# A change to a kernel

A Trainium2 kernel in raw Bass. Each change is traced through the code before it is run; then its result is given, and at the end why.

## The inputs

From the reference program:

~~~python
D_MODEL = 1024
BATCH = 1
SEQ = 256
DEPTH = 2
CHUNK = 64
N_A_LAYERS = DEPTH // 2
N_B_LAYERS = DEPTH - N_A_LAYERS
SSM_EXPAND = 2
D_INNER = SSM_EXPAND * D_MODEL
SSM_HEAD_DIM = 64
SSM_HEADS = D_INNER // SSM_HEAD_DIM
SSM_GROUPS = 8
SSM_HEADS_PER_GROUP = SSM_HEADS // SSM_GROUPS
D_STATE = 128
D_CONV = 4
CONV_DIM = D_INNER + 2 * SSM_GROUPS * D_STATE
D_IN_PROJ = 2 * D_INNER + 2 * SSM_GROUPS * D_STATE + SSM_HEADS
DT_MIN = 1e-3
DT_MAX = 1e-1
SB_HEADS = 16
SB_HEAD_DIM = D_MODEL // SB_HEADS
SB_WIDTH = SB_HEADS * SB_HEAD_DIM
Q_BLOCK = 128
D_FF = 4 * D_MODEL
DEEPNORM_ALPHA = (2 * DEPTH) ** 0.25
DEEPNORM_BETA = (8 * DEPTH) ** -0.25
LN_EPS = 1e-5
RMS_EPS = 1e-5
DEPTH_2 = 1
H_A = 8
HD_A = 64
W_A = H_A * HD_A
MOBA_BLOCK = 256
MOBA_TOPK = 3
Q_CHUNK = 64
NUM_BUCKETS = 32
MAX_EXACT = NUM_BUCKETS // 2
MAX_DISTANCE = 128
H_B = 4
HD_B = 128
W_B = H_B * HD_B
CONV_K = 4
DN_CHUNK = 64
N_GROUPS = 4
EXPERTS_PER_GROUP = 8
TOPK_IN_GROUP = 2
D_FF_EXPERT = 256
def setup_inputs(seed=0):
    out = dict(first_inputs(seed))
    for name, value in second_inputs(seed + 1).items():
        if name != "x":
            out[name + "_2"] = value
    return out
def setup_inputs(seed=0):
    import zlib
    import numpy as np
    out = dict(_drawn_inputs(seed))
    spreads = {}
    factors = {'ssm_conv_b': 3.473,
     'rel_bias_2': 3.225,
     'final_norm_w_2': 7.716,
     'norm1_w_2': 8.0,
     'norm2_w_2': 5.204,
     'b_mod_2': 3.135,
     'onorm_w_2': 8.0,
     'b_rg_2': 8.0,
     'b_re_2': 45.626}
    for name, (base, spread) in spreads.items():
        noise = np.random.default_rng([zlib.crc32(name.encode()), seed]).standard_normal(out[name].shape)
        drawn = base * np.exp(spread * noise) if base else spread * noise
        out[name] = jnp.asarray(drawn.astype(out[name].dtype))
    for name, factor in factors.items():
        out[name] = (out[name] * factor).astype(out[name].dtype)
    return out
~~~

## The kernel

This version passes the check below. Parts that the changes do not touch are left out, as marked.

~~~python
from contextlib import ExitStack
import concourse.bass as bass
from concourse import mybir
F32 = mybir.dt.float32
F32R = mybir.dt.float32r
ACT = mybir.ActivationFunctionType
ALU = mybir.AluOpType
AX_X = mybir.AxisListType.X
P = 128
T = 256
TT = T // P
D = 1024
# ... lines 13 to 20 left out
GROUPS = 8
# ... lines 22 to 110 left out
def wait(eng, sem, value):
    if isinstance(value, int) and value <= 0:
        return
    eng.wait_ge(sem, value)
# ... lines 115 to 121 left out
def build(nc, x, weights, small, consts, levels, onehot, cols, rows, ln_rows, rms_rows, b_mod, rel_bias, out):
    with ExitStack() as ctx:
# ... lines 124 to 128 left out
        PS = ctx.enter_context(nc.psum_tensor("banks", [P, 8, 512], F32))
# ... lines 130 to 148 left out
        before = const[:, slice(*CONST["before"])]
# ... lines 150 to 170 left out
        yTh = mem("yT_hi", 152, [P, 2, GROUPS, T], F32R)
# ... lines 172 to 269 left out
        S = Signals()
        raw_ready = [S[f"raw_ready{j}"] for j in range(RING)]
        def bank(n, m=1):
# ... lines 273 to 299 left out
        def _(act):
# ... lines 301 to 316 left out
                    tr_high(r, n, banks + t + 2 * (n % 2))
            def softplus(n, ready, before=0):
                act.wait_ge(S[ready[0]], ready[1])
                step(A(st[:, 0:n], sx[:, 0:n], ACT.Abs))
                A(st[:, 0:n], st[:, 0:n], ACT.Exp, scale=-1.0).then_inc(S[ready[2]], 1)
                act.wait_ge(S[ready[2]], before + 1)
                A(sw[:, 0:n], st[:, 0:n], ACT.Ln, bias=1.0).then_inc(S[ready[2]], 1)
            to_T(0)
            act.wait_ge(raw_ready[0], 16)
            for c in range(2):
                A(unit_half(hi[0], c), unit_half(raw[0], c), ACT.Copy).then_inc(S[("first_hi", "w_hi_done")[c]], 1)
            for j in range(1, AHEAD):
                split(j)
            act.wait_ge(S["const_in"], 64)
            A(small_hi[:, :], small_raw[:, :], ACT.Copy).then_inc(S["small_hi_done"], 1)
            A(pick[:, :], const[0:32, 0:32], ACT.Copy).then_inc(S["small_hi_done"], 1)
            A(cc["c"], cc["c"], ACT.Silu)
            for n in range(16):
                act.wait_ge(S["unit_done"], at("in", n) + 1)
                for c in range(2):
                    ct = 2 * n + c
                    A(acc[n % 2][:, c, :], PS[:, n % 4, c * T:(c + 1) * T], ACT.Identity,
                      bias=cc["conv_b"][:, ct:ct + 1], scale=cc["conv_w"][:, 4 * ct + 3:4 * ct + 4]
                      ).then_inc(S["conv_first"], 1)
                split(at("in", n) + AHEAD)
                act.wait_ge(S["conv_done"], n + 1)
                A(xbcT[:, 2 * n:2 * n + 2, :], acc[n % 2][:, :, :], ACT.Silu).then_inc(S["silu_done"], 1)
                if n == DT_AFTER:
                    act.wait_ge(S["narrow_mm"], 1)
                    A(dt_rows[:, :], PS[0:32, 4, 0:T], ACT.Copy).then_inc(S["narrow_sb"], 1)
                if n == DT_AFTER + 2:
                    act.preload_act_table_set("natural_log_exp_and_others")
                    step(A(rr["a_log"], rr["a_log"], ACT.Exp))
                    softplus(64, ("dt_read", 1, "dt_exp"))
            def z_read(n):
                act.wait_ge(S["unit_done"], at("in", 16 + n) + 1)
                A(zT[:, 2 * n:2 * n + 2, :], PS[:, (1, 7)[n % 2], :].rearrange("p (c t) -> p c t", c=2), ACT.Silu
                  ).then_inc(S["z_done"], 1)
                split(at("in", 16 + n) + AHEAD)
            act.wait_ge(S["small_mm"], 1 + 1)
            A(csT_hi[:, :], PS[0:32, 6, 0:T], ACT.Copy).then_inc(S["csT_done"], 1)
            z_read(0)
            def y_square(g):
                act.wait_ge(S["yg_done"], 2 * g + 2)
                wait(act, S["ms_done"], g)
                A(ysq[:, :, :], zT[:, 2 * g:2 * g + 2, :], ACT.Square).then_inc(S["sq_done"], 1)
            def y_high(g):
                for c in range(2):
                    act.wait_ge(S["yn_done"], 2 * g + c + 1)
                    A(yTh[:, c, g, :], zT[:, 2 * g + c, :], ACT.Copy).then_inc(S["yhi"], 1)
            def decay(hp):
                g = hp // 2
                if hp % 2 == 0:
                    act.wait_ge(S["cb_mm"], g + 1)
                    wait(act, S["m_ready"], 2 * g - 2)
                    A(cbs[g % 2][:, :], PS[:, 0, 0:384], ACT.Copy).then_inc(S["cb_read"], 1)
                act.wait_ge(S["d_read"], hp + 1)
                A(dec[hp % 3][:, :, :], dec[hp % 3][:, :, :], ACT.Exp).then_inc(S["exp_done"], 1)
            decay(0)
            for hp in range(PAIRS):
                if hp < PAIRS - 1:
                    decay(hp + 1)
                if hp == 0:
                    z_read(1)
                if hp % 2 == 1 and hp < 12:
                    z_read(2 + hp // 2)
                if hp in (13, 15):
# ... lines 384 to 394 stand in the diff
            split(at("out") + 3 + AHEAD)
            def plain_splits(name, count, first=0):
                for n in range(first, first + count):
                    split(at(name, n) + AHEAD)
            def relu(m, e):
                if e < 2:
                    act.wait_ge(*(S["rows_done"], m + 1) if e == 0 else (S["unit_done"], up_at(m, 1) + 1))
                else:
                    act.wait_ge(S["unit_done"], up_at(m, e) + 1)
                A(rbuf[e % 2][:, :], PS[:, e if e < 2 else (e + 2) % 4, :], ACT.Relu).then_inc(S["relu_done"], 1)
            def rows_high(m, t):
                act.wait_ge(S["rows_tr"], 2 * m + t + 1)
                for e in range(2):
                    last = A(aTh[e][:, :, t * P:(t + 1) * P], tr_bank(0, 2 + t)[:, 2 * e:2 * e + 2, :], ACT.Copy)
                last.then_inc(S["act_hi"], 1)
            def mlp(m):
                name = f"mlp{m}"
                def high(e):
                    act.wait_ge(S["sq2_done"], CHUNKS * m + e + 1)
                    act.wait_ge(S["unit_done"], mlp_down_at(m, e - 2) + 1)
                    A(aTh[e % 2][:, :, :], sbuf[e % 2][:, :].rearrange("p (c t) -> p c t", c=2), ACT.Copy
                      ).then_inc(S["act_hi"], 1)
                relu(m, 1)
                split(up_at(m, 0) + AHEAD)
                rows_high(m, 1)
                split(up_at(m, 1) + AHEAD)
                relu(m, 2)
                split(up_at(m, 2) + AHEAD)
                for e in range(3, CHUNKS):
                    high(e - 1)
                    split(up_at(m, e) - 1 + AHEAD)
                    relu(m, e)
                    split(up_at(m, e) + AHEAD)
                high(CHUNKS - 1)
                split(mlp_down_at(m, 13) + AHEAD)
                split(mlp_down_at(m, 14) + AHEAD)
            def mod_read(i, bank):
                for c in range(4):
                    act.wait_ge(S["mod_sum"], 4 * i + c + 1)
                    A(mod[:, 2 * i + c // 2, 512 * (c % 2):512 * (c % 2) + 512], PS[:, bank + c, :], ACT.Copy
                      ).then_inc(S["mod_read"], 1)
            for i in range(4, 7):
                split(at("out") + i + AHEAD)
            tile_high(1, 0, 0)
            relu(0, 0)
            tile_high(1, 1, 0)
            rows_high(0, 0)
            split(at("out") + 7 + AHEAD)
            mlp(0)
            tile_high(2, 0, 4)
            tile_high(2, 1, 4)
            plain_splits("mlp0", 1, 31)
            mod_read(0, 0)
            def v_part(c):
                act.wait_ge(S["unit_done"], at("v", 2 * c + 1) + 1)
                for t in range(TT):
                    A(V[:, t, 512 * c:512 * c + 512], PS[:, 4 + 2 * c + t, :], ACT.Copy).then_inc(S["v_read"], 1)
            split(at("v", 0) + AHEAD)
            v_part(0)
            split(at("v", 1) + AHEAD)
            def kq_read(i, bank):
                act.wait_ge(S["unit_done"], kq_at(i) + 1)
                dst, scale = ((kT, 1.0), (qT, 0.125))[i % 2]
                A(dst[:, i // 2 * 2:i // 2 * 2 + 2, :], PS[:, bank, :].rearrange("p (c t) -> p c t", c=2),
                  ACT.Copy, scale=scale).then_inc(S["kq_read"], 1)
            for i in range(2):
                kq_read(i, 2 + i)
# ... lines 462 to 465 left out
            def soft(p):
                a = abuf[p % 2][:, :, :]
                act.wait_ge(S["att_scores"], p + 1)
                wait(act, S["att_top"], p - 1)
# ... lines 470 to 559 left out
            def probT(n):
                act.wait_ge(S["att_second"], SB_PAIRS + n + 1)
                wait(act, S["att_values"], SB_PAIRS + n - 1)
# ... lines 563 to 566 left out
            def s_exp(n):
                act.wait_ge(S["att_top"], SB_PAIRS + n + 1)
                wait(act, S["att_second"], SB_PAIRS + n - 1)
# ... lines 570 to 648 left out
            def moe(nt):
# ... lines 650 to 653 left out
                def y_high(g):
                    for c in range(2):
                        act.wait_ge(S["yg_sb"], 2 * g + c + 1)
                        A(ygh[:, 512 * c:512 * c + 512], yg[:, 512 * c:512 * c + 512], ACT.Copy).then_inc(S["yg_hi"], 1)
# ... lines 658 to 667 left out
                for e in range(EXPERTS + 1):
# ... lines 669 to 678 left out
                    if nt == 1 and g and n == 1:
                        y_high(g - 1)
                    if e >= 1:
                        split(down_at(e - 1) + AHEAD)
                if nt == 1:
                    y_high(3)
# ... lines 685 to 699 left out
        def _(pe):
# ... lines 701 to 769 left out
            def small_columns(b, rows, n):
                for t in range(TT):
                    last = pe.transpose(PS[:, b, T + 64 * t:T + 64 * t + n], rows[:, t * P:(t + 1) * P],
                                        ident[0:n, 0:n])
                return last
            def in_unit(n):
                unit_T(at("in", n), hT, [PS[:, n % 4, c * T:(c + 1) * T] for c in range(2)])
            def z_half(n, c):
                if c == 0:
                    pe.wait_ge(*(S["conv_done"], 14) if n == 0 else (S["z_done"], max(n - 1, 1)))
                last = half_T(at("in", 16 + n), c, hT, PS[:, (1, 7)[n % 2], c * T:(c + 1) * T])
                if c == 1:
                    last.then_inc(S["unit_done"], 1)
            for n in range(16):
                wait(pe, S["conv_done"], n - 3)
                in_unit(n)
                if n == DT_AFTER:
                    pe.wait_ge(S["small_lo_done"], 1)
                    small_rows(4, 0, 32).then_inc(S["narrow_mm"], 1)
                if n == DT_AFTER + 1:
                    pe.wait_ge(S["narrow_sb"], 1)
                    small_columns(4, dt_rows, 32).then_inc(S["small_mm"], 1)
            da = da_all.rearrange("p (t n) -> p t n", t=TT)
            pe.wait_ge(S["da_done"], 1)
            mm(PS[:, 5, 0:32], triu, da[:, 0, :], start=True, stop=True)
            mm(PS[:, 5, 32:64], ones, da[:, 0, :], start=True, stop=False)
            mm(PS[:, 5, 32:64], triu, da[:, 1, :], start=False, stop=True)
            mm(PS[0:32, 6, 0:T], da[:, 0, :], triu_ones, start=True, stop=False)
            mm(PS[0:32, 6, P:T], da[:, 1, :], triu, start=False, stop=True).then_inc(S["small_mm"], 1)
            def x_rows(n):
                pe.wait_ge(*(S["conv_done"], 13 + n) if n < 4 else (S["x_read"], n - 3))
                t, k = n // 4, 4 * (n % 4)
                for c in range(4):
                    last = pe.transpose(tr_bank(n, X_BANKS[n % 4])[:, c, :], xbcT[:, k + c, t * P:(t + 1) * P], ident)
                last.then_inc(S["xtr_done"], 1)
            pe.wait_ge(S["silu_done"], 8)
            for n in range(2):
                x_rows(n)
            z_half(0, 0)
            for n in range(2, 4):
                x_rows(n)
            z_half(0, 1)
            for n in range(4, 8):
                x_rows(n)
            z_half(1, 0)
            pe.wait_ge(S["silu_done"], 16)
            pe.wait_ge(S["small_read"], 2)
            pe.wait_ge(S["x_read"], 8)
            def scores(g):
                wait(pe, S["cb_read"], g)
                b, c = xbcT[:, 16 + g, :], xbcT[:, 24 + g, :]
                mm(PS[:, 0, 0:256], b[:, 0:P], c, start=True, stop=True)
                mm(PS[:, 0, 256:384], b[:, P:T], c[:, P:T], start=True, stop=True).then_inc(S["cb_mm"], 1)
            def running(hp):
                wait(pe, S["d_read"], hp - 1)
                for c in range(2):
                    o, one = PS[:, 2 + hp % 2, c * T:(c + 1) * T], pick[:, 2 * hp + c:2 * hp + c + 1].to_broadcast([32, P])
                    mm(o, one, csT_hi[:, :], start=True, stop=False)
                    last = mm(o, one, csT_lo[:, :], start=False, stop=True)
                last.then_inc(S["csb_done"], 1)
            def head_y(hp):
                pe.wait_ge(S["m_ready"], hp + 1)
                wait(pe, S["y_read"], hp - 1)
                for c in range(2):
                    o, n, m = PS[64 * c:64 * c + 64, 4 + hp % 2, 0:T], 2 * hp + c, dec[hp % 3][:, c, :]
                    mm(o, X[:, 0, 64 * n:64 * n + 64], m[:, 0:T], start=True, stop=False)
                    last = mm(o[:, P:T], X[:, 1, 64 * n:64 * n + 64], m[:, T:T + P], start=False, stop=True)
                last.then_inc(S["y_done"], 1)
            def group_sums(g):
                pe.wait_ge(S["sq_done"], g + 1)
                wait(pe, S["yn_done"], 2 * g)
                for t in range(TT):
                    for c in range(2):
                        last = mm(PS[:, 6, t:t + 1], ysq[:, c, t * P:(t + 1) * P], ones[:, 0:1],
                                  start=c == 0, stop=c == 1)
                last.then_inc(S["ms_done"], 1)
            def group_scale(g):
                pe.wait_ge(S["y_rstd"], g + 1)
                for t in range(TT):
                    last = mm(PS[:, 6, T + t * P:T + (t + 1) * P],
                              yrs[:, 2 * g + t:2 * g + t + 1].to_broadcast([P, P]), ident, start=True, stop=True)
                last.then_inc(S["ms_wide"], 1)
            yT = [lambda k: yTh[:, k % 2, k // 2, :], lambda k: yTl[:, k, :]]
            def out_tile(n, t):
                pe.wait_ge(S["ylo"], 4 * (n % 4) + 4)
                return tile_N(at("out", n), t, yT, 4 * (n % 4), 4, [[PS[:, b, :] for b in OUT_BANKS[n // 4]]],
                              n % 4 == 0, n % 4 == 3)
            def out_unit(n):
                for t in range(TT):
                    last = out_tile(n, t)
                last.then_inc(S["unit_done"], 1)
            def out_early(i):
                pe.wait_ge(*((S["z_done"], 7 + i) if i < 2 else (S["d_read"], PAIRS - 3 + i)))
                last = out_tile(4 * (i // 2), i % 2)
                if i % 2:
                    last.then_inc(S["unit_done"], 1)
            scores(0)
            running(0)
            running(1)
            z_half(1, 1)
            for hp in range(PAIRS):
                if hp % 2 == 1 and hp < PAIRS - 1:
                    scores((hp + 1) // 2)
                if hp < PAIRS - 2:
                    running(hp + 2)
                if hp < 12:
                    z_half(2 + hp // 2, hp % 2)
# ... lines 877 to 892 stand in the diff
            last_two(lambda n, t: out_tile(3 + 4 * n, t))
            def mod_sum(i, bank, parts=range(4)):
                for c in parts:
                    mm(PS[:, bank + c, :], ones, mod[:, 2 * i + c // 2, 512 * (c % 2):512 * (c % 2) + 512], start=True,
                       stop=True).then_inc(S["mod_sum"], 1)
            def mlp(m, r, between):
                outs = [[PS[:, 4 + 2 * c + t, :] for t in range(TT)] for c in range(2)]
                def up_tile(e, t):
                    pe.wait_ge(S["tr_lo"], 4 * r + 2 * t + 2)
                    w = split_unit(up_at(m, e), KD)
                    for k in range(KD):
                        last = product(PS[:, t, T * e:T * e + T], [f(k)[:, t * P:(t + 1) * P] for f in hT],
                                       [s[:, k, :] for s in w], k == 0, k == KD - 1)
                    return last
                def rows_to_T(t):
                    pe.wait_ge(S["sq2_done"], CHUNKS * m + t + 1)
                    for c in range(4):
                        last = pe.transpose(tr_bank(0, 2 + t)[:, c, :], sbuf[t][:, c * P:(c + 1) * P], ident)
                    last.then_inc(S["rows_tr"], 1)
                def up(e):
                    pe.wait_ge(*(S["act_lo"], CHUNKS * m + e - 3) if e in (4, 5) else
                               (S["relu_done"], CHUNKS * m + (2 if e == 3 else e - 3)))
                    unit_T(up_at(m, e), hT, [PS[:, (e + 2) % 4, c * T:(c + 1) * T] for c in range(2)])
                def down_tile(e, t):
                    pe.wait_ge(S["act_lo"], CHUNKS * m + max(e + 1, 2))
                    return tile_N(mlp_down_at(m, e), t, tiles(aTh[e % 2], aTl[e % 2]), 0, 2, outs, e == 0,
                                  e == CHUNKS - 1)
                def down(e):
                    for t in range(TT):
                        last = down_tile(e, t)
                    last.then_inc(S["unit_done"], 1)
                to_T_tile(r, 0, h, 4 * r - 4, 0)
                between()
                up_tile(0, 0)
                up_tile(1, 0).then_inc(S["rows_done"], 1)
                to_T_tile(r, 1, h, 4 * r - 4, 0)
                rows_to_T(0)
                up_tile(0, 1).then_inc(S["unit_done"], 1)
                last = up_tile(1, 1)
                last.then_inc(S["unit_done"], 1)
                pe.wait_ge(S["relu_done"], CHUNKS * m + 1)
                half_T(up_at(m, 2), 0, hT, PS[:, 0, 0:T])
                rows_to_T(1)
                half_T(up_at(m, 2), 1, hT, PS[:, 0, T:2 * T]).then_inc(S["unit_done"], 1)
                wait(pe, S["mod_read"], 8 * m)
                down(0)
                for e in range(3, CHUNKS):
                    up(e)
                    down(e - 2)
                last_two(lambda n, t: down_tile(CHUNKS - 2 + n, t))
            mlp(0, 1, lambda: None)
            def v_tile(n, t):
                pe.wait_ge(S["tr_lo"], 8 + 2 * t + n % 2 + 1)
                return tile_N(at("v", n), t, hT, 4 * (n % 2), 4, [[PS[:, 4 + 2 * (n // 2) + c, :] for c in range(TT)]],
                              n % 2 == 0, n % 2 == 1)
            pe.wait_ge(S["relu_done"], CHUNKS)
            pe.wait_ge(S["mod_part"], 8)
            mod_sum(0, 0, (0,))
            to_T_tile(2, 0, h, 4, 4)
            mod_sum(0, 0, (1,))
            v_tile(0, 0)
            v_tile(1, 0)
            to_T_tile(2, 1, h, 4, 4)
            mod_sum(0, 0, (2, 3))
            for n in range(2):
                v_tile(n, 1).then_inc(S["unit_done"], 1)
            def kq_unit(i, bank):
# ... lines 960 to 963 left out
            def sb_scores(p):
                wait(pe, S["sb_zl"], p - 1)
# ... lines 966 to 976 left out
            def sb_sums(p):
                pe.wait_ge(S["att_top"], p + 1)
                wait(pe, S["att_normed"], p)
# ... lines 980 to 985 left out
            def sb_values(p):
                pe.wait_ge(S["att_weight"], p + 1)
                wait(pe, S["att_oT_lo"], p)
# ... lines 989 to 999 left out
            v_tile(2, 1).then_inc(S["unit_done"], 1)
            sb_scores(1)
            v_tile(3, 0)
            v_tile(3, 1).then_inc(S["unit_done"], 1)
# ... lines 1004 to 1018 left out
                    o_tile(0, 1).then_inc(S["unit_done"], 1)
# ... lines 1020 to 1026 left out
            o_tile(2, 1).then_inc(S["unit_done"], 1)
# ... lines 1028 to 1046 left out
                va_zb_tile(n, 1).then_inc(S["unit_done"], 1)
            va_zb_tile(3, 0)
            va_zb_tile(3, 1).then_inc(S["unit_done"], 1)
# ... lines 1050 to 1078 left out
            def s_scores(n):
                p, r = n // 2, slice(64 * (n % 2), 64 * (n % 2) + 64)
                wait(pe, S["att_top"], SB_PAIRS + n - 1)
# ... lines 1082 to 1084 left out
            def s_probT(n):
                pe.wait_ge(S["att_normed"], SB_PAIRS + n + 1)
                wait(pe, S["att_read"], SB_PAIRS + n - 1)
# ... lines 1088 to 1090 left out
            def s_values(n):
                p = n // 2
                pe.wait_ge(S["att_read"], SB_PAIRS + n + 1)
                wait(pe, S["att_oT_lo"], SB_PAIRS + p - 1)
# ... lines 1095 to 1182 left out
            for m in range(1, 7):
                for t in range(TT):
# ... lines 1185 to 1187 left out
                    if m >= 2:
                        wait(pe, S["xt_copied"], 2 * (m - 2) + t - 1)
# ... lines 1190 to 1192 left out
                for t in range(TT):
                    pe.wait_ge(S["u_read"], 2 * m + t - 1)
                    wait(pe, S["xt_copied"], 2 * (m - 1) + t - 1)
# ... lines 1196 to 1232 left out
            up_b_tile(0, 1).then_inc(S["unit_done"], 1)
            to_T_tile(5, 0, mm_a, 20, 0)
            up_b_tile(1, 1).then_inc(S["unit_done"], 1)
# ... lines 1236 to 1245 left out
                wout2_tile(n, 1).then_inc(S["unit_done"], 1)
            to_T_tile(6, 0, hn, 24, 0)
            for n in range(2, 4):
                wout2_tile(n, 1).then_inc(S["unit_done"], 1)
# ... lines 1250 to 1279 left out
            def moe(nt):
# ... lines 1281 to 1322 left out
                def scatter_half(g, t):
                    wait(pe, S["sc_read"], 2 * g + t)
# ... lines 1325 to 1348 left out
                for e in range(EXPERTS + 1):
# ... lines 1350 to 1352 left out
                    if 1 <= e < EXPERTS:
                        wait(pe, S["gu_done"], gated_by(e - 2 if nt == 1 else e - 1, nt))
# ... lines 1355 to 1364 left out
                    if e >= 1:
                        before_g, last_n = divmod(e - 1, 8)
                        if nt == 1 and last_n == 0:
                            wait(pe, S["yg_sb"], 2 * before_g)
# ... lines 1369 to 1381 left out
        def _(dve):
# ... lines 1383 to 1430 left out
                last.then_inc(S["conv_done"], 1)
                if n == DT_AFTER + 3:
                    softplus(dt_all, 64, S["dt_exp"])
                    stt(da_all.rearrange("p (t n) -> p t n", t=TT), dt_all.rearrange("p (t n) -> p t n", t=TT), -1.0,
                        rr["a_log"].rearrange("p (o n) -> p o n", o=1).to_broadcast([P, TT, 32]), ALU.mult, ALU.mult
                        ).then_inc(S["da_done"], 1)
                if n < 15:
                    split(at("in", n) + AHEAD)
                if n == DT_AFTER + 1:
                    dve.wait_ge(S["small_mm"], 1)
                    tt(sx.rearrange("p (t n) -> p t n", t=TT),
                       PS[:, 4, T:T + 128].rearrange("p (t n) -> p t n", t=TT)[:, :, 0:32],
                       rr["dt_bias"].rearrange("p (o n) -> p o n", o=1).to_broadcast([P, TT, 32]), ALU.add
                       ).then_inc(S["dt_read"], 1)
            dve.wait_ge(S["small_mm"], 1 + 1)
            ts(ncs, PS[:, 5, 0:64], -1.0, None, ALU.mult).then_inc(S["small_read"], 1)
            dve.wait_ge(S["csT_done"], 1)
            tt(csT_lo[:, :], PS[0:32, 6, 0:T], csT_hi[:, :].bitcast(F32), ALU.subtract).then_inc(S["small_read"], 1)
            for n in range(8):
                t, k = n // 4, 4 * (n % 4)
                dve.wait_ge(S["xtr_done"], n + 1)
                tt(X[:, t, k * P:(k + 4) * P].rearrange("p (n d) -> p n d", d=64),
                   PS[:, X_BANKS[n % 4], :].rearrange("p (n d) -> p n d", d=64),
                   dt_all[:, 32 * t + 2 * k:32 * t + 2 * k + 8].rearrange("p (n o) -> p n o", o=1
                                                                         ).to_broadcast([P, 8, 64]),
                   ALU.mult).then_inc(S["x_read"], 1)
                if n == 3:
                    split(at("in", 15) + AHEAD)
            def decay_arg(hp):
                dve.wait_ge(S["csb_done"], hp + 1)
                wait(dve, S["y_done"], hp - 2)
                for c in range(2):
                    n, o = 2 * hp + c, PS[:, 2 + hp % 2, c * T:(c + 1) * T]
                    stt(dec[hp % 3][:, c, 0:T], o, ncs[:, n:n + 1], mask_neg, ALU.add, ALU.add)
                    last = stt(dec[hp % 3][:, c, T:T + P], o[:, P:T], ncs[:, 32 + n:33 + n], mask_neg[:, 0:P],
                               ALU.add, ALU.add)
                last.then_inc(S["d_read"], 1)
            def skip(hp):
                dve.wait_ge(S["y_done"], hp + 1)
                wait(dve, S["yg_done"], hp - 1)
                stt(ysk[hp % 2][:, :], xbcT[:, hp, :], cc["skip"][:, hp:hp + 1], PS[:, 4 + hp % 2, 0:T], ALU.mult,
                    ALU.add).then_inc(S["y_read"], 1)
            def mean_square(g):
                dve.wait_ge(S["ms_done"], g + 1)
                ts(yrs[:, 2 * g:2 * g + 2], PS[:, 6, 0:2], 1.0 / 256, RMS_EPS, ALU.mult, ALU.add
                   ).then_inc(S["ms_read"], 1)
            def y_norm(g):
                dve.wait_ge(S["ms_wide"], g + 1)
                for c in range(2):
                    ct = 2 * g + c
                    stt(zT[:, ct, :], zT[:, ct, :], cc["norm_w"][:, ct:ct + 1], PS[:, 6, T:2 * T], ALU.mult,
                        ALU.mult).then_inc(S["yn_done"], 1)
            def y_low(g):
                for c in range(2):
                    dve.wait_ge(S["yhi"], 2 * g + c + 1)
                    tt(yTl[:, 2 * g + c, :], zT[:, 2 * g + c, :], yTh[:, c, g, :].bitcast(F32), ALU.subtract
                       ).then_inc(S["ylo"], 1)
            decay_arg(0)
            decay_arg(1)
            split(at("in", 16) + AHEAD)
            for hp in range(PAIRS):
                if hp < PAIRS - 2:
                    decay_arg(hp + 2)
                skip(hp)
                if hp == 0:
                    split(at("in", 17) + AHEAD)
                if hp % 2 == 1 and hp < 12:
# ... lines 1498 to 1511 stand in the diff
            y_norm(6)
            mean_square(7)
            y_low(6)
            y_norm(7)
            y_low(7)
            split(at("out") + 3 + AHEAD)
            def plain_splits(name, count, first=0):
                for n in range(first, first + count):
                    split(at(name, n) + AHEAD)
            def halves():
                return [(c, slice(512 * c, 512 * c + 512)) for c in range(2)]
            def ln_sum(r, t, last_unit, banks):
                dve.wait_ge(*(S["tile_done"], r + 1) if t == 0 else (S["unit_done"], last_unit))
                if r == 0:
                    dve.wait_ge(S["x_again"], 16)
                for c, s in halves():
                    b = (OUT_BANKS if r == 0 else O_BANKS)[c][t] if r in (0, 2) else banks + 2 * c + t
                    last = stt(pre[:, t, s], h[:, t, s], ALPHA, PS[:, b, :], ALU.mult, ALU.add)
                step(last)
            def ln_stats(t):
                for c, s in halves():
                    last = dve.bn_stats(stats[:, t, c, :], pre[:, t, s])
                step(last)
                step(dve.bn_aggr(mv[:, t, :], stats[:, t, :, :].rearrange("p c s -> p (c s)")))
                ts(veps[:, t:t + 1], mv[:, t, 1:2], LN_EPS, None, ALU.add).then_inc(S["ln_var"], 1)
            def ln_gain(r, t):
                dve.wait_ge(S["row_in"], 16 * r + 16)
                step(stt(pre[:, t, :], pre[:, t, :], mv[:, t, 0:1], ln_row[:, 0, :], ALU.subtract, ALU.mult))
            def ln_bias(r, t):
                dve.wait_ge(S["ln_rstd"], TT * r + t + 1 if r < 3 else 6 + 2 * t + 1)
                for c, s in halves():
                    stt(h[:, t, s], pre[:, t, s], rstd[:, t:t + 1], ln_row[:, 1, s], ALU.mult, ALU.add
                        ).then_inc(S["h_half"], 1)
            def layer_norm(r, last_unit, banks):
                ln_sum(r, 0, last_unit, banks)
                ln_stats(0)
                ln_gain(r, 0)
                ln_bias(r, 0)
                ln_sum(r, 1, last_unit, banks)
                tile_low(r + 1, 0, banks)
                ln_stats(1)
                ln_gain(r, 1)
                ln_bias(r, 1)
                if r != 1:
                    square(r // 2, 0)
                tile_low(r + 1, 1, banks)
                if r != 1:
                    rows_low(r // 2, 0)
            def square(m, e):
                dve.wait_ge(S["relu_done"], CHUNKS * m + e + 1)
                if e >= 3:
                    dve.wait_ge(S["act_lo"], CHUNKS * m + e - 1)
                tt(sbuf[e % 2][:, :], rbuf[e % 2][:, :], rbuf[e % 2][:, :], ALU.mult).then_inc(S["sq2_done"], 1)
            def rows_low(m, t):
                dve.wait_ge(S["act_hi"], CHUNKS * m + t + 1)
                for e in range(2):
                    c = slice(t * P, (t + 1) * P)
                    last = tt(aTl[e][:, :, c], tr_bank(0, 2 + t)[:, 2 * e:2 * e + 2, :], aTh[e][:, :, c].bitcast(F32),
                              ALU.subtract)
                last.then_inc(S["act_lo"], 1)
            def mlp(m, mods):
                name = f"mlp{m}"
                def low(e):
                    dve.wait_ge(S["act_hi"], CHUNKS * m + e + 1)
                    tt(aTl[e % 2][:, :, :], sbuf[e % 2][:, :].rearrange("p (c t) -> p c t", c=2),
                       aTh[e % 2][:, :, :].bitcast(F32), ALU.subtract).then_inc(S["act_lo"], 1)
                square(m, 1)
# ... lines 1579 to 1626 left out
            def negative(p):
                dve.wait_ge(S["att_read"], p + 1)
                wait(dve, S["att_second"], p - 1)
                stt(nbuf[p % 2][:, :, :], scores_of(p), 0.0, abuf[p % 2][:, :, :], ALU.max, ALU.add
                    ).then_inc(S["att_top"], 1)
            def positive(p):
                dve.wait_ge(S["att_top"], p + 1)
                wait(dve, S["att_values"], p - 1)
# ... lines 1635 to 1725 left out
            def s_max(n):
                dve.wait_ge(S["att_scores"], SB_PAIRS + n + 1)
                wait(dve, S["att_weight"], SB_PAIRS + 2 * n - 2)
# ... lines 1729 to 1941 left out
            def moe(nt):
# ... lines 1943 to 1972 left out
                def y_low(g):
                    for c, s in halves():
                        dve.wait_ge(S["yg_hi"], 2 * g + c + 1)
                        tt(ygl[:, s], yg[:, s], ygh[:, s].bitcast(F32), ALU.subtract).then_inc(S["yg_lo"], 1)
# ... lines 1977 to 1993 left out
                for e in range(EXPERTS + 1):
                    g, n = divmod(e, 8)
                    if nt == 1 and g and n == 1:
                        group_y(g - 1)
                    if e >= 1:
                        low(e - 1)
                    if e < EXPERTS:
                        split(gate_up_at(e, 0) + AHEAD)
                        if e:
                            gated(e)
                        split(gate_up_at(e, 1) + AHEAD)
                    if nt == 1 and g and n == 2:
                        y_low(g - 1)
                    if nt == 1 and g and n in (3, 5):
                        add_half(g - 1, n // 2 - 1)
                    if nt == 1 and g < 3 and n in (4, 6):
                        group_low(g + 1, n // 2 - 2)
                    if e >= 1:
                        split(down_at(e - 1) + AHEAD)
                if nt == 1:
                    last_y()
                    y_low(3)
                    for c, s in halves():
                        for t in range(TT):
                            dve.wait_ge(S["sc_last"], 2 * c + t + 1)
                            tt(h[:, t, s], h[:, t, s], PS[:, LAST_BANKS[t][c], :], ALU.add).then_inc(S["moe_done"], 1)
                else:
                    dve.wait_ge(S["unit_done"], UNITS)
                    for t in range(TT):
                        for c, s in halves():
                            step(tt(pre[:, t, s], PS[:, 3 + 2 * c + t, :], mod[:, 5, s], ALU.mult))
                    for c, s in halves():
                        for t in range(TT):
                            tt(h[:, t, s], h[:, t, s], pre[:, t, s], ALU.add).then_inc(S["moe_done"], 1)
            crowd = dve.value_load(most[0:1, 0:1], min_val=0, max_val=T)
            with dve.If(crowd <= CROWD):
                moe(1)
            with dve.Else():
                moe(2)
            for t in range(TT):
                dve.wait_ge(S["rms_sq"], 2 * TT + TT + t + 1)
                tt(ms8[:, 2 * t:2 * t + 1], ms8[:, 2 * t:2 * t + 1], ms8[:, 2 * t + 1:2 * t + 2], ALU.add
                   ).then_inc(S["ms_sum"], 1)
                dve.wait_ge(S["ms_sum"], t + 1)
                ts(veps[:, t:t + 1], ms8[:, 2 * t:2 * t + 1], 1.0 / D, EPS2, ALU.mult, ALU.add).then_inc(S["ln_var"], 1)
            for t in range(TT):
                dve.wait_ge(S["ln_rstd"], 12 + t + 1)
                dve.wait_ge(S["final_in"], 16)
                for s in [slice(0, D)] if t == 0 else [slice(0, 512), slice(512, D)]:
                    stt(fin[:, t, s], h[:, t, s], rstd[:, t:t + 1], final_row[:, s], ALU.mult, ALU.mult
                        ).then_inc(S["fin_ready"], 1)
        @block.gpsimd
        def _(pool):
            pool.memset(mhalf, -0.5).then_inc(S["pool_init"], 1)
            pool.wait_ge(S["pool_init"], 1)
            def gated(hp):
                pool.wait_ge(S["y_read"], hp + 1)
                pool.wait_ge(S["z_done"], hp // 2 + 1)
                pool.tensor_tensor(zT[:, hp, :], ysk[hp % 2][:, :], zT[:, hp, :], ALU.mult).then_inc(S["yg_done"], 1)
            def y_rstd(g):
                pool.wait_ge(S["ms_read"], g + 1)
                a = yrs[:, 2 * g:2 * g + 2]
                pool.tensor_tensor(a, a, mhalf[:, 0:2], ALU.pow).then_inc(S["y_rstd"], 1)
            for hp in range(PAIRS):
                pool.wait_ge(S["exp_done"], hp + 1)
                pool.wait_ge(S["cb_read"], hp // 2 + 1)
                d = dec[hp % 3][:, :, :]
                pool.tensor_tensor(d, d, cbs[hp // 2 % 2][:, :].rearrange("p (o n) -> p o n", o=1
                                                                          ).to_broadcast([P, 2, 384]),
# ... lines 2063 to 2072 stand in the diff
                wait(pool, S["mod_part"], n - 1)
                pool.dma_start(mraw[n % 2][:, :, :].rearrange("p s n -> p (s n)"), weights[FIRST[f"mod{n // 4}"] + n % 4]
                               ).then_inc(S[f"mod_raw{n % 2}"], 16)
            def rstd_of(first, tiles=(0, 1)):
                for n, t in enumerate(tiles):
                    pool.wait_ge(S["ln_var"], first + n + 1)
                    pool.tensor_tensor(rstd[:, t:t + 1], veps[:, t:t + 1], mhalf[:, 0:1], ALU.pow
                                       ).then_inc(S["ln_rstd"], 1)
            def layer_norm(r):
                wait(pool, S["h_half"], 4 * r)
                pool.dma_start(ln_row[:, :, :].rearrange("p a d -> p (a d)"),
                               ln_rows[r:r + 1, :].to_broadcast([P, 2 * D])).then_inc(S["row_in"], 16)
                rstd_of(TT * r, (0, 1) if r < 3 else (0, 0, 1, 1))
            layer_norm(0)
            pool.wait_ge(S["tr_lo"], 4 + 4)
            pool.memset(mod[:, :, :], 0.0).then_inc(S["pool_init"], 1)
            pool.wait_ge(S["pool_init"], 2)
            pool.dma_start(mod[0:1, :, :].rearrange("p a d -> p (a d)"), b_mod).then_inc(S["mod_in"], 16)
            for n in range(16):
                mod_load(n)
            layer_norm(1)
            layer_norm(2)
            pool.wait_ge(S["unit_done"], at("mlp1"))
            for n in range(16, 24):
                mod_load(n)
            pool.wait_ge(S["mod_part"], 24)
            pool.dma_start(rms_row[0][:, :], rms_rows[:, 0:D].to_broadcast([P, D])).then_inc(S["rms_rows_in"], 16)
            pool.memset(relb[32:33, :], 1.0).then_inc(S["pool_init"], 1)
            pool.wait_ge(S["pool_init"], 2 + 1)
            pool.dma_start(relb[0:32, :], rel_bias).then_inc(S["tab_in"], 16)
            pool.dma_start(tabs[:, 0:TABLE_W], onehot).then_inc(S["tab_in"], 16)
            pool.dma_start(rms_row[1][:, :], rms_rows[:, D:2 * D].to_broadcast([P, D])).then_inc(S["rms_rows_in"], 16)
            layer_norm(3)
            pool.dma_start(h_dram.rearrange("(t p) d -> p t d", p=P), h[:, :, :]).then_inc(S["h_saved"], 16)
            pool.wait_ge(S["tab_sb"], 1)
            pool.dma_start(table_dram[:, 0:TABLE_W - 1], tabs[0:H_A, TABLE_W:2 * TABLE_W - 1]).then_inc(S["tab_out"], 16)
            pool.wait_ge(S["tab_out"], 16)
            pool.wait_ge(S["h_half"], 16 + 4)
            pool.dma_start(hank[:, :, :], bass.AP(table_dram, 0, [[1, P], [TABLE_W, H_A], [1, T]])
                           ).then_inc(S["hank_in"], 16)
            pool.wait_ge(S["att_weight"], SB_PAIRS + 2 * H_A)
            pool.dma_start(lev[:, :, :].rearrange("p a b -> p (a b)"), levels).then_inc(S["lev_in"], 16)
            pool.wait_ge(S["l2_ms"], 1)
            pool.tensor_tensor(l2r, l2r, mhalf[:, 0:1].to_broadcast([P, 16]), ALU.pow).then_inc(S["l2_rstd"], 1)
            def wide(m):
                return m.rearrange("p (o n) -> p o n", o=1).to_broadcast([P, 4, P])
            for t in range(TT):
                pool.wait_ge(S["kk_read"], t + 1)
                a = Ub[:, 4 * t:4 * t + 4, :]
                pool.tensor_tensor(a, a, wide(before), ALU.mult).then_inc(S["kk_masked"], 1)
            pool.wait_ge(S["vk_read"], 3)
            pool.wait_ge(S["lev_in"], 16)
            for m in range(1, 7):
                for t in range(TT):
                    pool.wait_ge(S["n_read"], t + 1)
                    if m >= 2:
                        pool.wait_ge(S["u_mm"], 2 * (m - 1) + t - 1)
                    b = slice(4 * t, 4 * t + 4)
                    pool.tensor_tensor(LT[:, b, :], NT[:, b, :], wide(lev[:, m, :]), ALU.mult
                                       ).then_inc(S["lt_done"], 1)
            pool.wait_ge(S["o_stat"], 1)
            pool.tensor_tensor(rs8, rs8, mhalf, ALU.pow).then_inc(S["o_rstd"], 1)
            pool.wait_ge(S["unit_done"], at("wout2"))
            pool.dma_start(h[:, :, :], h_dram.rearrange("(t p) d -> p t d", p=P)).then_inc(S["h_back"], 16)
            rstd_of(10)
            pool.wait_ge(S["h_half"], 24 + 4)
            pool.iota(slots[:, :], pattern=[[1, P]], base=0, channel_multiplier=0,
# ... lines 2140 to 2237 left out
~~~

## The check

Each version is built for the chip and then run in the instruction-level simulator with its race detector on. The run must end, and the outputs must be finite and agree with the reference within bounds. A version can fail by a data race, a semaphore race, a deadlock, NaN or inf, wrong values, a read of memory that it has not written, or a refusal by the build. The simulator fills memory that was never written with NaN and refuses most reads of bytes that still belong to an earlier tile.

## Change 1, to the kernel above

~~~diff
--- before.py
+++ after.py
@@ -384,11 +384,10 @@
                     split(at("out") + hp // 2 - 6 + AHEAD)
                 if hp % 2 == 1 and hp >= 3:
                     y_square((hp - 3) // 2)
-                if hp % 2 == 0 and hp >= 8:
-                    y_high((hp - 8) // 2)
+                if hp % 2 == 0 and hp >= 6:
+                    y_high((hp - 6) // 2)
+            y_high(5)
             y_square(GROUPS - 1)
-            y_high(4)
-            y_high(5)
             split(at("out") + 2 + AHEAD)
             y_high(6)
             y_high(7)
@@ -877,16 +876,17 @@
                 head_y(hp)
                 if hp >= 12:
                     out_early(hp - 12)
+                if hp % 2 == 0 and hp >= 4:
+                    group_sums((hp - 4) // 2)
                 if hp % 2 == 1 and hp >= 5:
-                    group_sums((hp - 5) // 2)
-                if hp % 2 == 0 and hp >= 6:
-                    group_scale((hp - 6) // 2)
-            group_scale(GROUPS - 3)
+                    group_scale((hp - 5) // 2)
+            out_tile(1, 0)
             group_sums(GROUPS - 2)
-            out_unit(1)
+            out_tile(1, 1).then_inc(S["unit_done"], 1)
             group_scale(GROUPS - 2)
+            out_tile(5, 0)
             group_sums(GROUPS - 1)
-            out_unit(5)
+            out_tile(5, 1).then_inc(S["unit_done"], 1)
             group_scale(GROUPS - 1)
             out_unit(2)
             out_unit(6)
@@ -1498,14 +1498,12 @@
                     split(at("in", 18 + hp // 2) + AHEAD)
                 if hp in (13, 15):
                     split(at("out") + hp // 2 - 6 + AHEAD)
+                if hp % 2 == 0 and hp >= 4:
+                    mean_square((hp - 4) // 2)
+                if hp % 2 == 1 and hp >= 7:
+                    y_low((hp - 7) // 2)
                 if hp % 2 == 1 and hp >= 5:
-                    mean_square((hp - 5) // 2)
-                if hp % 2 == 0 and hp >= 6:
-                    y_norm((hp - 6) // 2)
-                if hp % 2 == 1 and hp >= 9:
-                    y_low((hp - 9) // 2)
-            y_norm(5)
-            y_low(4)
+                    y_norm((hp - 5) // 2)
             mean_square(6)
             y_low(5)
             split(at("out") + 2 + AHEAD)
@@ -2063,10 +2061,10 @@
                                    ALU.mult).then_inc(S["m_ready"], 1)
                 if hp >= 1:
                     gated(hp - 1)
-                if hp % 2 == 0 and hp >= 6:
-                    y_rstd((hp - 6) // 2)
+                if hp % 2 == 1 and hp >= 5:
+                    y_rstd((hp - 5) // 2)
             gated(PAIRS - 1)
-            for g in range(5, GROUPS):
+            for g in range(6, GROUPS):
                 y_rstd(g)
             pool.dma_start(h[:, :, :], x.rearrange("(t p) d -> p t d", p=P)).then_inc(S["x_again"], 16)
             def mod_load(n):
~~~

### Trace

1. Hunks in order.
 - ACT loop: `y_high(g)` moves from even `hp >= 8` to even `hp >= 6`. After the loop come `y_high(5)`, then `y_square(7)`; `y_high(4)` leaves the tail. Touches `yTh`, `zT`, `yn_done`, `yhi`.
 - PE: `group_sums` goes to even `hp >= 4`, `group_scale` to odd `hp >= 5`. The tail splits `out_unit(1)` and `out_unit(5)` into tiles around the sums. Touches bank 6, `ms_done`, `ms_wide`, `unit_done`.
 - DVE: `mean_square` on even `hp >= 4`, `y_low` on odd `hp >= 7`, `y_norm` on odd `hp >= 5`. Tail loses `y_norm(5)` and `y_low(4)`.
 - POOL: `y_rstd` on odd `hp >= 5`; the tail range starts at 6.

2. Is every group handled once, in order? PAIRS is 16 (2048 / 128), GROUPS 8.
 - ACT: `y_high` at 6, 8, 10, 12, 14 gives 0 to 4, then 5, 6, 7. `y_square` at 3 to 15 gives 0 to 6, then 7.
 - PE: sums at 4 to 14 give 0 to 5, then 6, 7. Scales at 5 to 15 give 0 to 5, then 6, 7.
 - DVE: `mean_square` 0 to 5, then 6, 7. `y_norm` at 5 to 15 gives 0 to 5, then 6, 7. `y_low` at 7 to 15 gives 0 to 4, then 5, 6, 7.
 - POOL: at 5 to 15 gives 0 to 5, then `range(6, GROUPS)` gives 6, 7.
 The counts behind each cumulative wait therefore keep their meaning, and each semaphore here still has one incrementing engine.

3. First trip, g = 0: can PE at hp 4 hang? `group_sums(0)` waits `sq_done` 1, made by ACT at hp 3 in `y_square(0)`, which needs `yg_done` 2. POOL at hp 2 runs `gated(1)`, needing `y_read` 2 from DVE's `skip(1)`. ACT at hp 3 first runs `decay(4)`, needing `d_read` 5, from `decay_arg(4)` in DVE trip 2. None of these stands behind PE trip 4. DVE trip 4 then waits `ms_done` 1; POOL trip 5 waits `ms_read` 1; PE trip 5 waits `y_rstd` 1; DVE trip 5 `y_norm(0)` waits `ms_wide` 1. That closes forward.

4. Does POOL trip 5 depend on something after PE's `group_scale(0)`? POOL first waits `exp_done` 6 (ACT `decay(5)`, trip 4), then `gated(4)` waits `y_read` 5 (DVE `skip(4)`, trip 4, ahead of `mean_square(0)`). PE trip 5 calls `head_y(5)` before the scale and needs `m_ready` 6, incremented by POOL before `gated` and `y_rstd`. No cycle.

5. Middle trip, even h = 12. PE: `out_early(0)` wants `z_done` 7 (`z_read(6)`, ACT trip 9) and `ylo` 4 (`y_low(1)`, DVE trip 9). `group_sums(4)` wants `sq_done` 5 (ACT trip 11) and `yn_done` 8 (`y_norm(3)`, DVE trip 11, fed by `group_scale(3)` in PE trip 11). ACT trip 12's `y_high(3)` wants `yn_done` 7 and 8, again trip 11. DVE trip 13's `y_low(3)` wants `yhi` 7 and 8, from ACT trip 12. ACT's `y_square(5)` in trip 13 wants `yg_done` 12 (`gated(11)`, POOL trip 12) and `ms_done` 5 (PE trip 12). Every dependency points to an earlier trip, or to an earlier place in the same one.

6. Last trips: the splits on ACT and DVE at hp 13 and 15 precede the moved calls. The body of `split` is left out, so what it waits for is open; `out_early(1)` in PE trip 13 and `out_early(3)` in trip 15 finish `out` units 0 and 4 before the scales that follow. `out_early(2)` and `(3)` use `d_read` 15 and 16, produced in DVE trips 12 and 13. PE trip 15's `group_scale(5)` wants `y_rstd` 6, in POOL trip 15, from `mean_square(5)` in DVE trip 14.

7. Tail, the tightest place.
 - PE: `out_tile(1, 0)` waits `ylo` 8, met by `y_low(3)` in trip 13. `group_sums(6)` waits `sq_done` 7 (ACT trip 15) and `yn_done` 12 (DVE trip 15). `out_tile(1, 1)` signals the unit.
 - `group_scale(6)` waits `y_rstd` 7: POOL after `gated(15)`, then `ms_read` 7 from `mean_square(6)`, whose `ms_done` 7 is already out.
 - `out_tile(5, 0)` waits `ylo` 8. `group_sums(7)` waits `sq_done` 8 and `yn_done` 14. ACT reaches `y_square(7)` after `y_high(5)` (`yn_done` 12, met). DVE reaches `y_norm(6)` after `y_low(5)` (`yhi` 12 from that `y_high(5)`) and a split.
 - `out_tile(5, 1)` and `group_scale(7)` follow; `mean_square(7)` needs `ms_done` 8. `y_low(6)` needs `yhi` 14, from ACT's `y_high(6)`, which also follows a split.
 The chain ends with `y_low(7)`, giving `ylo` 16.

8. Can two engines meet in bank 6? `group_sums(g)` waits `yn_done` 2g, so the DVE reads in `y_norm(g-1)` have ended. `mean_square(g)` reads `PS[:, 6, 0:2]` and `group_scale(g)` writes the bank only after `y_rstd` g+1, which follows `ms_read` g+1. `y_norm(g)` waits `ms_wide`. The new order is still sum, scale, sum, scale, including 5, 6, 7. The Trainium skill's PSUM page makes a same-bank access by two engines an error and says `first_mm` clears written-bits, not data; the two-column sums finish before the scale's `start=True`.

9. Does splitting the out units disturb accumulation? Units 1 and 5 are non-starting products into `OUT_BANKS`, whose definition is left out. `out_early` already keeps an `OUT_BANKS[0]` accumulation open over `group_sums` and `group_scale` calls in the earlier version. Tile order within each unit is unchanged, and the increment stays on tile 1's last matmul; TensorE matmuls complete in program order.

10. Data hazards of the earlier copies. `ysq` is one buffer: `y_square(g)` still waits `ms_done` g. `zT` is rewritten by `y_norm(g)` only after the sq, ms and wide chain, which covers `y_square(g)`. `y_high` waits `yn_done`; `y_low` waits `yhi`, so a same-engine read after `y_norm` is covered too. `yrs` has separate columns per group.

11. Could `yTh`, now written from ACT trip 6 instead of 8, lie over something live? Its occupants at 152 KiB are not printed. Its `[2, GROUPS, T]` shape would match `X` by half and group; `X` columns of group g are last read by `head_y(2g+1)`, which precedes `yg_done`, `sq_done` and `yn_done` for g, so that overlay would be ordered. Operands `hT`, used by `z_half` through trip 11, would already have clashed at trip 8. `yTl` cannot be settled beyond its dependencies.

12. Weighing: no count, wait or bank order breaks on the printed lines. The riskiest new access is the earlier `group_sums` write into bank 6 against `y_norm`, closed by `wait(pe, S["yn_done"], 2 * g)`. What remains open is an unseen memory overlay. The version should pass.

Verdict before the run: it passes the check (chance of passing: 93 in 100).

### Result

The version passed the check. It also gave the right result on a Trainium2 chip.

## Why change 1 passed

A near version failed with a data race:

~~~text
PsumBankConflict: PSUM bank conflict (core 0): PE WRITE(banks) and the earlier DVE READ(banks) both use PSUM bank 6, partitions 0-31, and nothing orders them: the earlier instruction is DVE instruction #187 and engine PE is only synchronized with DVE instructions through #179.
[cut]
~~~

From that version to this one:

~~~diff
--- before.py
+++ after.py
@@ -837,4 +837,5 @@
             def group_sums(g):
                 pe.wait_ge(S["sq_done"], g + 1)
+                wait(pe, S["yn_done"], 2 * g)
                 for t in range(TT):
                     for c in range(2):
@@ -844,5 +845,4 @@
             def group_scale(g):
                 pe.wait_ge(S["y_rstd"], g + 1)
-                wait(pe, S["yn_done"], 2 * g)
                 for t in range(TT):
                     last = mm(PS[:, 6, T + t * P:T + (t + 1) * P],
@@ -881,9 +881,11 @@
                 if hp % 2 == 1 and hp >= 5:
                     group_scale((hp - 5) // 2)
+            out_tile(1, 0)
             group_sums(GROUPS - 2)
-            out_unit(1)
+            out_tile(1, 1).then_inc(S["unit_done"], 1)
             group_scale(GROUPS - 2)
+            out_tile(5, 0)
             group_sums(GROUPS - 1)
-            out_unit(5)
+            out_tile(5, 1).then_inc(S["unit_done"], 1)
             group_scale(GROUPS - 1)
             out_unit(2)
~~~

The place most likely to break is PSUM bank 6. PE's `group_sums(g)` writes `PS[:, 6, t:t + 1]` while DVE's `y_norm(g - 1)` reads `PS[:, 6, T:2 * T]`: different columns, one bank. The Trainium skill's PSUM page decides it: two engines in the same bank and quadrant at once collide whatever the address, so PE needs a semaphore.

For the loop's middle groups, `y_norm(g - 1)` runs in DVE trip 2g+3 and `group_sums(g)` in PE trip 2g+4. The other printed waits reach no further than DVE trip 2g+2: `sq_done` leads back to `skip(2 * g + 1)`, and `head_y` to `skip(2g+2)` and `decay_arg(2g+4)`. Only `wait(pe, S["yn_done"], 2 * g)` in `group_sums` covers `y_norm(g - 1)`. It also covers the following `group_scale(g)`, which PE issues later.

The near version had that wait only in `group_scale`, after the sums had already written. Its message reports exactly this: a PE write and an earlier DVE read in bank 6, with PE synchronized only through #179 and the read at #187. The message does not name the read, but `mean_square(g - 1)` is already ordered through `ms_read` and `y_rstd`, and the wait that the repair moves is on `yn_done`, which `y_norm` raises, so the read is `y_norm`'s. The kernel before the change has the wait in `group_sums` too.

The trace in hindsight. Step 8 decided it: `group_sums(g)` waits for `yn_done` 2g before writing bank 6, so the reads of `y_norm(g-1)` have ended. The last step named that same access and line.



Steps 6 and 7 lean on the left-out body of `split`; step 7 does not say what its splits wait for. Step 9 relies on the unprinted `OUT_BANKS`, and step 11 guesses at the overlay under `yTh`. The passing check and the right chip result show no failure from those in the runs made; they do not show which buffers share the bytes.

To carry over. When PE work on a shared PSUM bank is moved one trip earlier or later, check that the first PE write into the bank, not only the write to the same columns, waits for the last DVE read of that bank.
